# Hybrid transformer block: attention, Hyena convolution, pooling, mixture of experts

A Trainium2 kernel in Tile, and a series of changes to it. Each change is traced through the code, then its result is given.

The kernel normalises and modulates the input, projects it with ten `w_in` groups, and runs two attentions, a spectral convolution and a pooling path before the output projection and a routed mixture of experts. `Weights` streams weights through two `raw` slots, and the `ada1` weights through the `wh` and `wl` slots as well. It splits a projection weight into `hi` and `lo` tiles in two `wh` and two `wl` slots, and `mm3` multiplies the parts in three TensorE matmuls. Partway through a projection group, `mid` accumulates the `ada2` modulation rows, and `ada_fin` writes each row to `rowd`, from which later DMAs broadcast it. Generators interleave projection work with the attention loops, so the order in which Python steps them is the program order. Semaphores come from tracked reads and writes of tiles, and a tile waits at its first write until a slot of its tag is free.

## The inputs

The reference program's inputs, by name, type and shape:

~~~text
x: float32 [1, 512, 1024]
c: float32 [1, 1024]
ctx: float32 [1, 256, 1024]
c_ctx: float32 [1024]
norm1_g: float32 [1, 1024]
norm2_g: float32 [1, 1024]
ada_w: float32 [1, 1024, 6144]
ada_b: float32 [1, 6144]
w_in: float32 [1, 1024, 2560]
w_out: float32 [1, 1024, 1024]
a_lambda: float32 [1, 4, 32]
a_subln_g: float32 [1, 64]
b_rpb: float32 [1, 4, 15, 31]
pool_w: float32 [1, 4, 64, 64]
pool_scale: float32 [1, 256]
hy_short_w: float32 [1, 3, 768]
hy_short_b: float32 [1, 768]
hy_f_w1: float32 [1, 33, 64]
hy_f_b1: float32 [1, 64]
hy_f_w2: float32 [1, 64, 64]
hy_f_b2: float32 [1, 64]
hy_f_w3: float32 [1, 64, 1024]
hy_f_b3: float32 [1, 1024]
hy_skip: float32 [1, 2, 256]
router_w: float32 [1024, 16]
router_b: float32 [16]
moe_w1: float32 [1, 16, 1024, 512]
moe_w3: float32 [1, 16, 1024, 512]
moe_w2: float32 [1, 16, 512, 1024]
final_g: float32 [1024]
~~~

## The kernel

This version passes the check below. Parts that the changes do not touch are left out, as marked.

~~~python
import math
from contextlib import ExitStack
import concourse.bass as bass
import concourse.tile as tile
from concourse import mybir
from concourse._compat import with_exitstack
F32 = mybir.dt.float32
F32R = mybir.dt.float32r
I32 = mybir.dt.int32
AF = mybir.ActivationFunctionType
ALU = mybir.AluOpType
AX = mybir.AxisListType
PSUM = bass.MemoryType.PSUM
DRAM = bass.MemoryType.DRAM
S = 512
CTX = 256
D = 1024
NE = 16
EPS = 1e-6
ND, ND_LO = 2, 2
NS = NE + ND
NX = 10
NSM = 9
BIG = 1.0e30
TWO_PI_INV = 1.0 / (2.0 * math.pi)
MAGIC = 12582912.0
PI_A = 6.28125
PI_B = 0.0019350051879882812
PI_C = 3.0199159819567e-07
PI_MAX = 3.1415925
C_ID, C_ROT, C_BONE, C_ONES, C_LT = 0, 128, 256, 384, 512
C_IOTA = 640
C_TOK = 768
C_BEF = 772
C_VAL = 788
C_KEY = 796
NC_A = 812
OOB = 1024.0
HALF = 0.49609375
W_WIN = (0, 8, 24, 32)
@with_exitstack
def tile_hybrid_block(ctx, tc, ins, out):
    nc = tc.nc
    V, A, G, T, SY = nc.vector, nc.scalar, nc.gpsimd, nc.tensor, nc.sync
    def open_pool(name, side=None, space=None):
        st = ExitStack()
        kw = {"space": space} if space is not None else {"reuse_waits": "tile"}
        if side is not None:
            kw["side"] = side
        return st.enter_context(tc.tile_pool(name=name, bufs=1, **kw)), st
    def classes(pool, *sizes):
        def get(shape, dt, name, bufs=None):
            n = 4 * math.prod(shape[1:])
            for size, cnt in sizes:
                if n <= size:
                    return pool.tile(shape, dt, tag=f"c{size}", name=name, bufs=cnt)
            raise ValueError(name)
        return get
    def f(ap):
        return ap.bitcast(F32)
    def split(hi, lo, src, eng=None):
        A.copy(hi, src)
        (eng or V).tensor_sub(lo, src, f(hi))
    def mm3(ps, a, b, start, stop):
        T.matmul(ps, a[0], b[0], start=start, stop=False)
        T.matmul(ps, a[0], b[1], start=False, stop=False)
        T.matmul(ps, a[1], b[0], start=False, stop=stop)
# ... lines 68 to 73 left out
    dr = ctx.enter_context(tc.tile_pool(name="dr", bufs=1, space=DRAM))
    NRAW, NWH = 2, 2
    class Weights:
        def __init__(self, srcs, ahead=2, tags=("raw",)):
            self.srcs, self.ahead, self.tags = srcs, ahead, tags
            self.raw, self.hi, self.ld, self.n = {}, {}, {}, 0
        def load(self, upto):
            for i in range(len(self.raw), min(upto, len(self.srcs))):
                tag = self.tags[i % len(self.tags)]
                pool = rawp if tag == "raw" else wsp
                t = pool.tile([128, 2048], F32, tag=tag, name="raw", bufs=2)
                self.ld[i] = SY.dma_start(t, self.srcs[i][0])
                self.raw[i] = t
        def split(self, upto):
            for i in range(len(self.hi), min(upto, len(self.srcs))):
                self.load(i + 1)
                if not self.srcs[i][1]:
                    self.hi[i] = None
                    continue
                hi = wsp.tile([128, 2048], F32R, tag="wh", name="wh", bufs=NWH)
                lo = wsp.tile([128, 2048], F32R, tag="wl", name="wl", bufs=NWH)
                if len(self.srcs[i]) > 2:
                    self.srcs[i][2](self.raw[i])
                split(hi, lo, self.raw[i], self.srcs[i][1])
                self.hi[i] = [hi, lo]
        def next(self):
            self.n += 1
            return self.get(self.n - 1)
        def get(self, i):
            self.load(i + 1 + self.ahead)
            self.split(i + 1)
            if self.hi[i] is None:
                return self.raw[i]
            return self.hi[i]
    def behind(ins, first, sync=True):
        kind = mybir.DependencyClass.Sync if sync else mybir.DependencyClass.NoSync
        tc.add_manual_dep(ins.ins, first.ins.name, mybir.DependencyInfo(kind, mybir.DependencyReason.DATA),
                          reason="load order")
    def run(g):
        for _ in g:
            pass
    def weave_n(main, fill):
        for n in main:
            for _ in range(n):
                next(fill, None)
        run(fill)
    def weave_part(main, fill):
        for n in main:
            for _ in range(n):
                next(fill, None)
    def chain(*gs):
        for g in gs:
            yield from g
    cvec = cst.tile([128, 8, 2], F32, name="cvec")
    SY.dma_start(cvec, ins["cc"])
    ca = cst.tile([128, NC_A], F32, name="ca")
# ... lines 130 to 139 left out
    vec = cst.tile([128, ins["vec"].shape[1]], F32, name="vec")
# ... lines 141 to 146 left out
    w1s = cst.tile([33, 64], F32, name="w1s")
    G.dma_start(w1s, ins["hw1"])
    w2s = cst.tile([64, 66], F32, name="w2s")
    G.dma_start(w2s, ins["hw2"])
    epsb = cst.tile([128, 1], F32, name="epsb")
    V.memset(epsb, EPS)
    xd, cd = ins["x"], ins["ctx"]
    kspec = dr.tile([2, 2, 128, 4, 256], F32, name="kspec")
    qd = dr.tile([2, 256, 512], F32, name="qd")
    kd = dr.tile([2, 256, 768], F32, name="kd")
    bqd = dr.tile([128, 2, 512], F32, name="bqd")
    bkd = dr.tile([128, 2, 768], F32, name="bkd")
    bvd = dr.tile([768, 256], F32, name="bvd")
    avd = dr.tile([768, 256], F32, name="avd")
    mixd = dr.tile([4, 128, 2, 2, 512], F32, name="mixd")
    rowd = dr.tile([4, 1024], F32, name="rowd")
    xld = dr.tile([512, 1024], F32, name="xld")
    hld = dr.tile([512, 1024], F32, name="hld")
    psx, psx_s = open_pool("psx", None, PSUM)
    pst, pst_s = open_pool("pst", None, PSUM)
    def xbank(name, shape=(128, 512)):
        return psx.tile(list(shape), F32, tag="x", name=name, bufs=2)
    def jbank(name, shape=(128, 512)):
        return psx.tile(list(shape), F32, tag="j", name=name, bufs=2)
    def tbank(name, shape=(128, 512)):
        return pst.tile(list(shape), F32, tag="t", name=name, bufs=4)
    W1 = Weights([(ins["ada1"][c], None) for c in range(8)], ahead=5, tags=("raw", "wh", "wl"))
    htp, htp_s = open_pool("htp", "right")
    def hslot(i, shape, name):
        return htp.tile(shape, F32R, tag=f"h{i}", name=name, bufs=1)
    dftp, dftp_s = open_pool("dftp", "left")
    t1, t1_s = open_pool("t1", "right")
    def rstd_of(dst, ssq, n):
        A.activation(dst, ssq, AF.Sqrt, scale=1.0 / n, bias=epsb)
        V.reciprocal(dst, dst)
    def load_x(src, nt, first=None):
        xs = []
        for j in range(nt):
            t = t1.tile([128, 1024], F32, tag="xin", name="xin", bufs=6)
            d = SY.dma_start(t, src[j * 128:(j + 1) * 128, :])
            if first is not None:
                behind(d, first, False)
            xs.append(t)
        return xs
    def norm_x(xs):
        nt = len(xs)
        rs = t1.tile([128, nt], F32, name=f"rs{nt}")
        for j in range(nt):
            s1 = t1.tile([128, 1024], F32, tag="xsq", name="xsq", bufs=1)
            A.activation(s1, xs[j], AF.Square, accum_out=rs[:, j:j + 1])
        rstd_of(rs, rs, 1024.0)
        for j in range(nt):
            V.tensor_scalar_mul(xs[j], xs[j], rs[:, j:j + 1])
# ... lines 200 to 213 left out
    dftf = [[dftp.tile([128, 2, 4, 128], F32R, name=f"fwd{ft}{q}") for q in range(2)] for ft in range(2)]
# ... lines 215 to 225 left out
    def filters():
        p = xbank("f1", (64, 512))
        T.matmul(p, w1s, zt, start=True, stop=True)
        yield 0
        h1 = fw([64, 512], F32, "h1")
        sine(h1, p, w2s[:, 64:65])
        yield 1
        p = xbank("f2", (64, 512))
        T.matmul(p, w2s[:, 0:64], h1, start=True, stop=True)
        h2 = fw([65, 512], F32, "h2")
        V.memset(h2[64:65, :], 1.0)
        sine(h2[0:64, :], p, w2s[:, 65:66])
        yield 1
        for n in range(2):
            hh = fw([128, 4, 2, 256], F32, "hh")
            sqs = fw([128, 2, 256], F32, "sqs")
            for j in range(4):
                p = xbank("f3")
                T.matmul(p, h2[:, j * 128:(j + 1) * 128], w3s[:, n * 512:(n + 1) * 512], start=True, stop=True)
                V.tensor_tensor(hh[:, j], p.rearrange("p (a c) -> p a c", a=2),
                                dec[:, j, None, :].to_broadcast([128, 2, 256]), op=ALU.mult)
                sq = fw([128, 2, 256], F32, "sq") if j else sqs
                A.activation(sq, hh[:, j], AF.Square)
                if j:
                    V.tensor_add(sqs, sqs, sq)
                if n == 0 and j in (1, 2):
                    for q in range(2):
                        behind(G.dma_start(dftf[j - 1][q], ins["dftf"][:, j - 1, q]), W1.ld[LD_D])
# ... lines 254 to 260 left out
            yield 1
            ss = xbank("ss", (128, 256))
            for dd in range(2):
                T.matmul(ss, ones, sqs[:, dd, :], start=(dd == 0), stop=(dd == 1))
            rn = fw([128, 256], F32, "rn")
            A.activation(rn, ss, AF.Sqrt, bias=epsb)
            V.reciprocal(rn, rn)
            V.tensor_scalar_mul(rn, rn, 1.0 / 512.0)
            for ft in range(2):
                fwd = dftf[ft]
                pk = []
                for m in range(4):
                    p = xbank("fk", (128, 256))
                    for st in range(2):
                        j = (m % 2) * 2 + st
                        mm3(p, [w[:, st, m, :] for w in fwd], [w[:, j] for w in hsp["s" if m < 2 else "d"]],
                            st == 0, st == 1)
                    if m % 2 == 0:
                        t2 = fw([128, 2, 256], F32, "fk")
                        pk.append(t2)
                    V.tensor_tensor(t2[:, m % 2], p, rn, op=ALU.mult)
                    if m == 0:
# ... lines 283 to 286 left out
                G.tensor_add(k[:, 1, :], pk[1][:, 0], pk[1][:, 1])
                G.tensor_sub(k[:, 2, :], pk[0][:, 0], pk[0][:, 1])
                G.tensor_sub(k[:, 3, :], pk[1][:, 1], pk[1][:, 0])
                G.dma_start(kspec[n, ft], k)
    sl = cst.tile([128, 8, 2], F32, name="sl")
    A.activation(sl, cvec, AF.Silu)
    sl32 = htp.tile([128, 8, 32], F32, name="sl32")
    V.tensor_copy(sl32, sl[:, :, 0:1].to_broadcast([128, 8, 32]))
    pm = pst.tile([128, 16, 2], F32, tag="t", name="pm", bufs=4)
    md = cst.tile([128, 16, 2], F32, name="md")
    m1 = cst.tile([128, 8, 2], F32, name="m1")
    sel = cst.tile([34, 2], F32, name="sel")
    V.memset(sel, 0.0)
    for q in (0, 32):
        V.tensor_copy(sel[q:q + 2], ident[q:q + 2, q:q + 2])
    adr = [t1.tile([34, 256], F32, name=f"adr{i}") for i in range(2)]
    for t in adr:
        V.memset(t, 0.0)
    def ada1():
        for c in range(8):
            wv = W1.next().rearrange("p (k n) -> p k n", k=8)
            p = jbank("ad", (34, 256))
            for k in range(8):
                q = k % 2 * 32
                T.matmul(p[q:q + 2], sl[:, k, :], wv[:, k, :], start=(k < 2), stop=(k >= 6))
            r = adr[c % 2]
            A.copy(r[0:2], p[0:2])
            V.tensor_copy(r[32:34], p[32:34])
            for m in range(2):
                T.matmul(pm[:, c * 2 + m, :], r[:, m * 128:(m + 1) * 128], sel, start=True, stop=True)
            yield
        V.tensor_tensor(md, pm, adab[:, :, None].to_broadcast([128, 16, 2]), op=ALU.add)
        V.tensor_scalar_add(m1, md[:, 8:16, :], 1.0)
        V.tensor_tensor(m1, m1, n1g[:, :, None].to_broadcast([128, 8, 2]), op=ALU.mult)
    def modulate(xs, vi):
        nt = len(xs)
        n = nt * 128
        for k in range(8):
            p = tbank("xt")
            for j in range(nt):
                T.transpose(p[:, j * 128:(j + 1) * 128], xs[j][:, k * 128:(k + 1) * 128], ident)
            hf = t1.tile([128, 512], F32, tag="hf", name="hf", bufs=2)
            if vi == 0:
                hi, lo = hT[0][k // 4][:, k % 4, :], hT[1][k // 4][:, k % 4, :]
            else:
                hi, lo = hC[0][:, k, :], hC[1][:, k, :]
            A.activation(hi, p[:, :n], AF.Identity, scale=m1[:, k, vi:vi + 1], bias=md[:, k, vi:vi + 1])
            V.tensor_scalar(hf[:, :n], p[:, :n], m1[:, k, vi:vi + 1], md[:, k, vi:vi + 1], op0=ALU.mult, op1=ALU.add)
            (G if k % 2 else V).tensor_sub(lo, hf[:, :n], f(hi))
            yield
    flt = filters()
    def some(g, n):
        for _ in range(n):
            next(g, None)
# ... lines 341 to 348 left out
    xs_c = load_x(cd, 2, W1.ld[7])
    run(modulate(xs_l, 0))
    norm_x(xs_c)
    run(modulate(xs_c, 1))
    t1_s.close()
    sbank = tbank
    def ada_acc(i):
        acc = htp.tile([64, 512], F32, tag="acc", name="acc", bufs=1)
        V.memset(acc, 0.0)
        for q in range(2):
            SY.dma_start(acc[q * 32:q * 32 + 1, :], ins["adab2"][i:i + 1, q * 512:(q + 1) * 512])
        return acc
    def ada_steps(cs, ts, acc):
        p = xbank("ad2", (64, 512))
        n = len(cs) * 2
        for e in range(n):
            t = ts[e // 2][:, (e % 2) * 1024:(e % 2) * 1024 + 1024]
            w = sl32[:, cs[e // 2] * 2 + e % 2, :]
            for q in range(2):
                T.matmul(p[q * 32:q * 32 + 32], w, t[:, q * 512:(q + 1) * 512], start=(e == 0), stop=(e == n - 1))
        V.tensor_add(acc, p, acc)
    mcol = cst.tile([128, 2, 8], F32, name="mcol")
    def ada_fin(i, acc):
        for q in range(2):
            A.dma_start(rowd[i:i + 1, q * 512:(q + 1) * 512], acc[q * 32:q * 32 + 1, :])
        if i in (1, 2):
            p = xbank("rcol", (128, 4, 2))
            for k in range(4):
                T.matmul(p[:, k, :], acc[:, k * 128:(k + 1) * 128], ident[0:64, 0:64:32], start=True, stop=True)
            V.tensor_copy(mcol[:, i - 1].rearrange("p (q k) -> p k q", q=2), p)
    GS = (1, 0, 9, 7, 8, 2, 4, 6, 5, 3)
    ADA_N = {0: 2, 9: 2, 7: 2, 8: 2, 2: 2, 4: 2, 6: 2, 5: 2}
    ada_seq = [(i, c) for i in range(4) for c in range(4)]
    ada_at = {}
    srcs, at = [(ins["w_in"][GS[0]], G)], {GS[0]: 0}
    for g, nx in zip(GS, GS[1:] + (None,)):
        if nx is not None:
            at[nx] = len(srcs)
            srcs.append((ins["w_in"][nx], G))
        ada_at[g] = [ada_seq.pop(0) for _ in range(ADA_N.get(g, 0))]
        for i, c in ada_at[g]:
            at[i, c] = len(srcs)
            srcs.append((ins["ada2"][i, c], None))
    at["wo"] = len(srcs)
    def gate_w(half):
        def go(t):
            t = t.rearrange("p (k n) -> p k n", k=4)
            g = gb["g1"][:, None, half * 512:(half + 1) * 512].to_broadcast([128, 4, 512])
            V.tensor_tensor(t, t, g, op=ALU.mult)
        return go
    gb = {}
    srcs += [(ins["w_out"][half * 2 + kh], G, gate_w(half)) for kh in (1, 0) for half in range(2)]
    W2 = Weights(srcs)
    acc_of = {}
    fins = []
    def flush():
        while fins:
            ada_fin(*fins.pop())
    def mid(g, get):
        k = GS.index(g) + 1
        flush()
        if k < len(GS):
            W2.split(at[GS[k]] + 1)
        seq = list(ada_at[g])
        while seq:
            i = seq[0][0]
            cs = [c for i_, c in seq if i_ == i]
            seq = seq[len(cs):]
            if cs[0] == 0:
                flush()
                acc_of[i] = ada_acc(i)
            ada_steps(cs, [W2.get(at[i, c]) for c in cs], acc_of[i])
            if cs[-1] == 3:
                fins.append((i, acc_of[i]))
    def proj_w(g):
        w = W2.get(at[g])
        return [t.rearrange("p (k n) -> p k n", k=8) for t in w]
    def proj_T(g, with_ctx, use, get=None):
        w = proj_w(g)
        for m in range(2):
            pl = jbank("pl")
            for k in range(8):
                mm3(pl, [t[:, k, m * 128:(m + 1) * 128] for t in w], [hT[q][k // 4][:, k % 4, :] for q in range(2)],
                    k == 0, k == 7)
                if k % 2 == 1:
                    yield
            pc = None
            if with_ctx:
                pc = jbank("pc", (128, 256))
                for k in range(8):
                    mm3(pc, [t[:, k, m * 128:(m + 1) * 128] for t in w], [hC[q][:, k, :] for q in range(2)],
                        k == 0, k == 7)
                    if k % 4 == 3:
                        yield
            if m == 0:
                mid(g, get)
            use(m, pl, pc)
    def proj_N(g, use, get):
        w = proj_w(g)
        for j in range(6):
            p = jbank("pn", (128, 256))
            for k in range(8):
                a = ([hT[q][k // 4][:, k % 4, j * 128:(j + 1) * 128] for q in range(2)] if j < 4 else
# ... lines 452 to 459 left out
    def put_mix(get, kt_, src):
        if kt_ // 2 in mixt:
            m = mixt[kt_ // 2]
            split(m[:, 0, kt_ % 2], m[:, 1, kt_ % 2], src)
            return
        put.append(kt_)
        t = get([128, 2, 512], F32R, "mx")
        split(t[:, 0], t[:, 1], src)
        SY.dma_start(mixd[kt_ // 2, :, :, kt_ % 2, :], f(t[:]))
    pw_, pw_s = open_pool("pw", "right")
    pw = classes(pw_, (2048, 3), (4096, 1), (6144, 1))
    lp = cst.tile([128, 2, 32], F32, name="lp")
    lr = cst.tile([128, 4], F32, name="lr")
# ... lines 473 to 479 left out
    def use_aqk(dst, rope, scale=1.0):
        def use(m, pl, pc):
            q = pw([128, 512], F32, "aq")
            A.activation(q, pl, AF.Copy, scale=scale)
            p = sbank("rp")
            T.matmul(p, rotp, q, start=True, stop=True)
            t = pw([128, 512], F32, "at")
            V.tensor_mul(t, p, rope[:, 1, :])
# ... lines 488 to 498 left out
    def put_v(dst, get):
        def use(j, p):
            t = get([128, 256], F32, "bvs")
            (A.copy if j % 2 else V.tensor_copy)(t, p)
            SY.dma_start(dst[j * 128:(j + 1) * 128, :], t)
        return use
    def projA():
        rope = pw([128, 2, 512], F32, "rope")
        G.dma_start(rope, ins["rope"])
        yield from proj_T(1, True, use_aqk(kd, rope), pw)
        yield from proj_T(0, False, use_aqk(qd, rope, -(32 ** -0.5)), pw)
# ... lines 510 to 516 left out
    x1T = hp_.tile([128, 4, 256], F32, name="x1T")
    x2c = hp_.tile([128, 2, 512], F32, name="x2c")
    dfti = [[hp_.tile([128, 2, 2, 256], F32R, name=f"inv{par}{q}") for q in range(2)] for par in range(2)]
    vt = hw([128, 2, 4, 256], F32R, "vt")
    def short_conv(u, g, m, pl):
        hb = pw([128, 512], F32, "hb")
        A.copy(hb.rearrange("p (r c) -> p c r", r=8), pl.rearrange("p (c r) -> p c r", r=8))
        ct = g * 2 + m
        A.activation(u, hb, AF.Identity, scale=shw[:, 6 + ct:7 + ct], bias=shb[:, ct:ct + 1])
        V.scalar_tensor_tensor(u[:, 1:512], hb[:, 0:511], shw[:, ct:ct + 1], u[:, 1:512], op0=ALU.mult, op1=ALU.add)
        V.scalar_tensor_tensor(u[:, 0:511], hb[:, 1:512], shw[:, 12 + ct:13 + ct], u[:, 0:511], op0=ALU.mult,
                               op1=ALU.add)
    def tr_time(u):
        p = sbank("ut")
        uu = u.rearrange("p (s q) -> p s q", q=2)
        for j in range(4):
            T.transpose(p[:, j * 128:(j + 1) * 128], uu[:, (j % 2) * 128:(j % 2) * 128 + 128, j // 2], ident)
        return p.rearrange("p (j c) -> p j c", j=4)
    def use_v(m, pl, pc):
        u = pw([128, 512], F32, "hu")
        short_conv(u, 2, m, pl)
        p = tr_time(u)
        split(vt[:, 0, :, m * 128:(m + 1) * 128], vt[:, 1, :, m * 128:(m + 1) * 128], p)
    def use_x1(m, pl, pc):
        u = pw([128, 512], F32, "hu")
        short_conv(u, 0, m, pl)
        p = tr_time(u)
        A.copy(x1T[:, :, m * 128:(m + 1) * 128], p)
    def use_x2(m, pl, pc):
        short_conv(x2c[:, m, :], 1, m, pl)
# ... lines 547 to 550 left out
    def spectra(n, src, ys, n0, n1):
        for ft in range(2):
            fwd = dftf[ft]
            K = hw([128, 4, 256], F32, "kt")
# ... lines 555 to 589 left out
            split(y[:, 0], y[:, 1], t)
            ys.append(y)
            if ft == 1:
                yield n1 - n1 // 2
    def hyconv():
# ... lines 595 to 597 left out
        for par in range(2):
            p = xbank("pz")
            gi = dfti[par]
            for st in range(2):
                for ft in range(2):
                    for cs in range(2):
                        mm3(p[:, st * 256:(st + 1) * 256],
                            [gi[q][:, ft, cs, st * 128:(st + 1) * 128] for q in range(2)],
                            [ys[ft][:, q, par * 2 + cs, :] for q in range(2)],
                            ft == 0 and cs == 0, ft == 1 and cs == 1)
            z = hw([128, 2, 256], F32, "zz")
            V.tensor_mul(z, p.rearrange("p (s c) -> p s c", s=2), x1T[:, par * 2:par * 2 + 2, :])
# ... lines 610 to 613 left out
        for m in range(2):
            p = xbank("py")
            for par in range(2):
                for ft in range(2):
                    for cs in range(2):
                        mm3(p[:, par * 256:(par + 1) * 256],
                            [ys[ft][:, q, par * 2 + cs, m * 128:(m + 1) * 128] for q in range(2)],
                            [dfti[par][q][:, ft, cs, :] for q in range(2)],
                            ft == 0 and cs == 0, ft == 1 and cs == 1)
            o = hw([128, 512], F32, "mo")
            for par in range(2):
# ... lines 625 to 629 left out
    def proj_rest():
        yield from proj_T(7, False, use_x1, pw)
        yield from proj_T(8, False, use_x2, pw)
        yield from proj_N(2, put_v(avd, pw), pw)
# ... lines 634 to 639 left out
    NRB, NRX = 2, 1
    rb_, rb_s = open_pool("rb", "left")
    gb["g1"] = rb_.tile([128, 1024], F32, tag="gb", name="g1b", bufs=1)
    SY.dma_start(gb["g1"], rowd[0].partition_broadcast(128))
    ap_, ap_s = open_pool("ap", "left")
    aw = classes(ap_, (2048, 2), (4096, 2), (6144, 6))
    pw_, pw_s = open_pool("pc", "right")
    pw = classes(pw_, (2048, 3), (2112, 3), (4096, 2), (6144, 1))
    LAG = 2
    def attnA():
        avs = aw([128, 6, 256], F32, "av")
        SY.dma_start(avs, avd.rearrange("(j p) c -> p j c", p=128))
        tiles = [(h, qt) for h in range(4) for qt in range(4)]
        qk, ss, st = {}, {}, {}
        def load(h):
            qs = aw([96, 2, 512], F32R, "qst")
            ks = aw([96, 2, 768], F32R, "kst")
            for cmp in range(2):
                r0 = h * 64 + cmp * 32
                for i, (qi, ki) in enumerate(((0, 0), (1, 0), (0, 1))):
                    SY.dma_start(f(qs[i * 32:(i + 1) * 32, cmp, :]), qd[qi, r0:r0 + 32, :])
                    SY.dma_start(f(ks[i * 32:(i + 1) * 32, cmp, :]), kd[ki, r0:r0 + 32, :])
            qk[h] = (qs, ks)
        def scores(h, qt, cmp):
            qs, ks = qk[h]
            s = pss.tile([128, 1024], F32, tag="s", name="s", bufs=2)
            q = qs[:, cmp, qt * 128:(qt + 1) * 128]
            T.matmul(s[:, 0:512], q, ks[:, cmp, 0:512], start=True, stop=True)
            T.matmul(s[:, 512:768], q, ks[:, cmp, 512:768], start=True, stop=True)
            ss[h, qt, cmp] = s
        def av(h, qp, aT):
            po = xbank("poA", (128, 256))
            for c in range(6):
                T.matmul(po, avs[:, c, (h // 2) * 128:(h // 2 + 1) * 128], aT[:, c, :], start=(c == 0), stop=(c == 5))
            rr = slice((h % 2) * 64, (h % 2) * 64 + 64)
            A.copy(st["os"][rr, qp * 256:(qp + 1) * 256], po[rr, :])
        def soft(ti, h, qt):
            if qt == 0 and h + 1 < 4:
                load(h + 1)
            ml = cst.tile([128, 4], F32, tag="ml", name="ml", bufs=6)
            e = aw([128, 2, 768], F32, "eA")
            for cmp in range(2):
                s = ss.pop((h, qt, cmp))
                V.tensor_reduce(ml[:, cmp:cmp + 1], s[:, 0:768], axis=AX.X, op=ALU.min)
                A.activation(e[:, cmp, :], s[:, 0:768], AF.Exp, scale=-1.0, bias=ml[:, cmp:cmp + 1],
                             accum_out=ml[:, 2 + cmp:3 + cmp])
                if ti + 1 < 16:
                    scores(*tiles[ti + 1], cmp)
            l = ml[:, 2:4]
            V.reciprocal(l, l)
# ... lines 690 to 696 left out
        def outp(h, qt):
            a = prob.pop((h, qt))
            qq = qt % 2
            if qt == 0 and h % 2 == 0:
                st["os"] = aw([128, 512], F32, "oA")
            if qq == 0:
                st["aT"] = aw([128, 6, 256], F32, "aT")
            aT = st["aT"]
            for g in range(2):
                n = 4 if g == 0 else 2
                p = xbank("tA", (128, n * 128))
                for i in range(n):
                    c = g * 4 + i
                    T.transpose(p[:, i * 128:(i + 1) * 128], a[:, c * 128:(c + 1) * 128], ident)
                (A.copy if g == 0 else V.tensor_copy)(aT[:, g * 4:g * 4 + n, qq * 128:qq * 128 + 128],
                                                      p.rearrange("p (c q) -> p c q", q=128))
# ... lines 713 to 733 left out
        scores(0, 0, 1)
        for ti, (h, qt) in enumerate(tiles):
            yield from soft(ti, h, qt)
            if ti >= LAG:
                yield from outp(*tiles[ti - LAG])
        for ti in range(16 - LAG, 16):
            yield from outp(*tiles[ti])
    near = {}
    def spill_b(m, shape, name, dst):
        if m == 0:
            near[name] = rb_.tile(shape, F32R, tag="rb", name=name + "0", bufs=NRB)
            return near[name], lambda: None
        t = pw(shape, F32R, name)
        return t, lambda: A.dma_start(dst, f(t[:]))
    def use_bk(m, pl, pc):
        t, put = spill_b(m, [128, 2, 768], "bk", bkd)
        split(t[:, 0, :512], t[:, 1, :512], pl)
        split(t[:, 0, 512:], t[:, 1, 512:], pc)
        put()
    def use_bq(m, pl, pc):
        q = pw([128, 512], F32, "bq")
        A.activation(q, pl, AF.Copy, scale=-0.125)
        t, put = spill_b(m, [128, 2, 512], "bq", bqd)
        split(t[:, 0], t[:, 1], q)
        put()
    icn = pw_.tile([128, 2, 512], F32, name="icn")
    G.dma_start(icn, ins["icnt"])
    pwt = cst.tile([128, 2, 128], F32, name="pwt")
    G.dma_start(pwt, ins["poolw"])
    late = []
    def use_pool(m, pl, pc):
        PAD = 8
# ... lines 766 to 784 left out
        def fin():
            p = jbank("pp")
            T.matmul(p, pwt[:, m, :], sm, start=True, stop=True)
            o = pw([128, 512], F32, "po")
            A.activation(o.rearrange("p (c r) -> p r c", r=8), p.rearrange("p (r c) -> p r c", r=8), AF.Copy,
                         scale=psc[:, m:m + 1])
            put_mix(pw, 4 + m, o)
        late.append(fin)
    def projB():
        yield from proj_T(4, True, use_bk, pw)
        yield from proj_T(6, False, use_pool, pw)
        for i, _ in enumerate(proj_N(5, put_v(bvd, pw), pw)):
            if i in (2, 3):
                late.pop(0)()
            yield
        yield from proj_T(3, False, use_bq, pw)
        flush()
        W2.n = at["wo"]
    LQ, LT = 2, 5
    NET, NEB = 2, 5
    def attnB():
        pw_s.close()
        htp_s.close()
        rel["rt"], _s = open_pool("rt", "right")
        ctx.enter_context(_s)
        rel["r2"], rel["r2_s"] = open_pool("r2", "right")
        for g in range(2):
            mixt[g] = rel["r2"].tile([128, 2, 2, 512], F32R, tag="r2", name=f"mix{g}", bufs=2)
# ... lines 813 to 816 left out
        def bw(shape, dt, name, n):
            return bp_.tile(shape, dt, tag=name, name=name, bufs=n)
        far = [bw([128, 2, 512], F32R, "bq", 1), bw([128, 2, 768], F32R, "bk", 1)]
        bvs = [(bw([128, 6, 128], F32, "bv", 2), bw([128, 3, 128], F32, "bvx", 2)) for _ in range(2)]
        b1 = [bw([128, 4, 256], F32, "bias", 2) for _ in range(2)]
        e1 = bw([128, 4, 256], F32, "eT", NET)
        o1 = bw([128, 512], F32, "oB", 2)
        tiles = [(h, qt) for h in range(4) for qt in range(4)]
        ld, sB, st = {}, {}, {}
        def load(hp):
            if hp == 0:
                bk, bq = near["bk"], near["bq"]
            else:
                bq, bk = far
                SY.dma_start(f(bk[:]), bkd)
                SY.dma_start(f(bq[:]), bqd)
            bv, bvx = bvs[hp]
            cs_ = slice(hp * 128, hp * 128 + 128)
            SY.dma_start(bv, bvd[:, cs_].rearrange("(j p) c -> p j c", p=128))
            SY.dma_start(bvx, bvd[64:448, cs_].rearrange("(j p) c -> p j c", p=128))
            ld[hp] = (bq, bk, bv, bvx)
        def load_bias(h):
            bias = b1[h] if h < 2 else bw([128, 4, 256], F32, "bias", 2)
            SY.dma_start(bias, ins["bias"][h])
            ld["b", h] = bias
        def scores(h, qt):
            bq, bk, _, _ = ld[h // 2]
            rr = slice((h % 2) * 64, (h % 2) * 64 + 64)
            p = jbank("sB")
            w0 = W_WIN[qt] * 8
            for (o0, k0) in ((0, w0), (256, 512)):
                mm3(p[:, o0:o0 + 256], [bq[rr, q, qt * 128:(qt + 1) * 128] for q in range(2)],
                    [bk[rr, q, k0:k0 + 256] for q in range(2)], True, True)
            sB[h, qt] = p
        load(0)
# ... lines 852 to 854 left out
        for ti, (h, qt) in enumerate(tiles):
            if qt == LQ and h + 1 < 4:
                load_bias(h + 1)
            if ti == LT:
                load(1)
            if qt == 0 and h % 2 == 0:
                st["os"] = o1 if h == 0 else bw([128, 512], F32, "oB", 2)
            _, _, bv, bvx = ld[h // 2]
            bias = ld["b", h]
            p = sB.pop((h, qt))
            e = bw([128, 512], F32, "eB", NEB)
            ml = cst.tile([128, 4], F32, tag="ml", name="ml", bufs=6)
            V.tensor_sub(e[:, :256], p[:, :256], bias[:, qt, :])
# ... lines 868 to 870 left out
            V.reciprocal(ml[:, 1:2], ml[:, 1:2])
            A.activation(e, e, AF.Copy, scale=ml[:, 1:2])
            yield 1
            if ti + 2 < 16:
                scores(*tiles[ti + 2])
            yield 1
            qq = qt % 2
            if qq == 0:
                st["eT"] = e1 if ti == 0 else bw([128, 4, 256], F32, "eT", NET)
            eT = st["eT"]
            p = xbank("tB")
            for i in range(4):
                T.transpose(p[:, i * 128:(i + 1) * 128], e[:, i * 128:(i + 1) * 128], ident)
            (A.copy if ti % 2 else V.tensor_copy)(eT[:, :, qq * 128:qq * 128 + 128],
                                                  p.rearrange("p (c q) -> p c q", q=128))
            if qq == 1:
                yield 1
                qp = qt // 2
                po = xbank("poB", (128, 256))
                for i in range(2):
                    T.matmul(po, bv[:, 4 + i, :], eT[:, 2 + i, :], start=(i == 0), stop=False)
                for q2 in range(2):
                    qt_ = qp * 2 + q2
                    for i in range(2):
                        vv_ = bv[:, (0 if qt_ == 0 else 2) + i, :] if qt_ in (0, 3) else bvx[:, qt_ - 1 + i, :]
                        T.matmul(po[:, q2 * 128:(q2 + 1) * 128], vv_, eT[:, i, q2 * 128:(q2 + 1) * 128], start=False,
                                 stop=(q2 == 1 and i == 1))
                rr = slice((h % 2) * 64, (h % 2) * 64 + 64)
                A.copy(st["os"][rr, qp * 256:(qp + 1) * 256], po[rr, :])
            if qt == 3 and h % 2 == 1:
                put_mix(None, 2 + h // 2, st["os"])
        flush()
    def load_mix(pool, g):
        mixt[g] = pool.tile([128, 2, 2, 512], F32R, name=f"mix{g}")
        SY.dma_start(f(mixt[g][:]), mixd[g])
# ... lines 906 to 908 left out
    RATE = 0.8
    acc_ = 0.0
    for n in attnA():
        acc_ += n * RATE
        while acc_ >= 1:
            acc_ -= 1
            next(fillB, None)
# ... lines 916 to 921 left out
    xl = [wd_.tile([128, 1024], F32, name=f"xl{j}") for j in range(4)]
    rw = wd_.tile([128, 8, 16], F32, name="rw")
    n2b = wd_.tile([128, 1024], F32, name="n2b")
    def wo_unit(w, half, j, kh, ks):
        p = psb.tile([128, 512], F32, tag="w", name="pw", bufs=4)
        for k in ks:
            mt = mixt[kh * 2 + k // 2]
            mm3(p, [mt[:, q, k % 2, j * 128:(j + 1) * 128] for q in range(2)],
                [w[q].rearrange("p (k n) -> p k n", k=4)[:, k, :] for q in range(2)], k == ks[0], k == ks[-1])
        xv = xl[j][:, half * 512:(half + 1) * 512]
        V.tensor_add(xv, p, xv)
    w2 = []
# ... lines 934 to 966 left out
    def brow(i, name):
        t = we([128, 1024], F32, name)
        SY.dma_start(t, rowd[i].partition_broadcast(128))
        return t
    lg = rt_.tile([128, 4, 16], F32, name="lg")
    rs2 = rt_.tile([128, 4], F32, name="rs2")
# ... lines 973 to 977 left out
    b16 = rt_.tile([128, 16], F32, name="b16")
# ... lines 979 to 981 left out
    rw2 = rt_.tile([128, 8, 16], F32, name="rw2")
# ... lines 983 to 986 left out
    def rlogit(j, half):
        p = psb.tile([128, 512], F32, tag="w", name="tH", bufs=4)
# ... lines 989 to 1028 left out
    exw = rt_.tile([128, 1], F32, name="exw")
# ... lines 1030 to 1034 left out
    MB = {"ohp": ("x", 4), "xT": ("x", 4), "ysb": ("y", 2), "yhi": ("x", 4), "hsum": ("x", 4), "hs": ("hs", 2), "hx": ("hx", 2)}
    def mp(shape, dt, name):
        tag, n = MB[name]
        return mo_.tile(shape, dt, tag=tag, name=name, bufs=n)
    def small(shape, name, dt=F32):
        return rs_.tile(shape, dt, name=name)
# ... lines 1041 to 1063 left out
    def ranks(dst, src, n, nm):
        t = small([128, n, 4, 2, 4], "rk" + nm)
        o = src[:, :, None, :].to_broadcast([128, n, 4, 4])
        m = src[:, :, :, None].to_broadcast([128, n, 4, 4])
        V.tensor_tensor(t[:, :, :, 0, :], o, m, op=ALU.is_equal)
        V.tensor_tensor(t[:, :, :, 1, :], o, m, op=ALU.is_gt)
        V.tensor_tensor(t[:, :, :, 0, :], t[:, :, :, 0, :], bef[:, None].to_broadcast([128, n, 4, 4]), op=ALU.mult)
        V.tensor_reduce(dst, t.rearrange("p n m a b -> p (n m) (a b)"), axis=AX.X, op=ALU.add)
# ... lines 1072 to 1081 left out
    M = small([128, 4, 16], "r_M")
# ... lines 1083 to 1131 left out
    def spread(ohp, q_, r_, msk, k4, nt):
        o = V.tensor_tensor(ohp[:, k4], iota[:, None, :].to_broadcast([128, 4, 128]),
                        r_[:, k4, None].to_broadcast([128, 4, 128]), op=ALU.is_equal)
        V.tensor_tensor(msk[:, k4], iota[:, None, 0:nt].to_broadcast([128, 4, nt]),
                        q_[:, k4, None].to_broadcast([128, 4, nt]), op=ALU.is_equal)
        return o
# ... lines 1138 to 1152 left out
    oht = [mo_.tile([128, 8, i + 1, NS], F32R, name=f"oht{i}") for i in range(2)]
    msk = mo_.tile([128, 8, NS], F32, name="msk")
# ... lines 1155 to 1161 left out
    NXG = 2
# ... lines 1163 to 1169 left out
    xgs = [mo_.tile([128, 1024], F32, tag="xg", name=f"xg{i}", bufs=NXG) for i in range(NXG)]
# ... lines 1171 to 1173 left out
    def gather(xg, tix, rows=128):
        return G.indirect_dma_start(out=xg[0:rows], out_offset=None, in_=hld[:, :],
                                    in_offset=bass.IndirectOffsetOnAxis(ap=tab["ids"][0:rows, 0, tix:tix + 1], axis=0),
                                    bounds_check=511, oob_is_err=False)
# ... lines 1178 to 1225 left out
    NRQ = 5
    RQ = [(rc_, "rq", NRQ)] * NRQ
    ring = ([(r2_, "r2a", 2)] * 2 + [(rb_, "rb", NRB)] * NRB + [(rx_, "rx", NRX)] * NRX +
            [(rawp, "raw", NRAW)] * NRAW + [(r2_, "r2", 2)] * 2 + RQ + W4)
    NS_ = len(ring)
    def ring_tile(i, name, dt=F32):
        pool, tag, n = ring[i % NS_]
        return pool.tile([128, 2048], dt, tag=tag, name=name, bufs=n)
    mw = ins["moe_w"]
    mwr = mw.rearrange("e c p n -> (e c p) n")
    g2b = rb_.tile([128, 1024], F32, tag="gb", name="g2b", bufs=1)
    SY.dma_start(g2b, rowd[3].partition_broadcast(128))
    def x_prep(xg, get, small=False):
        r = 64 if small else 128
        xT = get([128, 8, r], F32, "xT")
        for g in range(2):
            p = psm.tile([128, 4, r], F32, tag="tp", name="tpx", bufs=2)
# ... lines 1243 to 1250 left out
    def R(key, ins):
        rec.setdefault(key, ins)
        return ins
    def mm(st, ps, k, w, nk, key="-", pair=True):
        x = st["x"]
        if not st["small"]:
# ... lines 1257 to 1263 left out
    def up(st, c, w):
        if c == 0:
            tag, n = st.get("pt", ("h", 2))
            st["ph"] = psm.tile([128, 2, 512], F32, tag=tag, name="h", bufs=n)
        st["x"] = st["xT"]
        wv = k4v(w)
        for i in range(4):
            mm(st, st["ph"][:, c % 2, :], (c // 2) * 4 + i, wv[:, i, :], 8)
# ... lines 1272 to 1286 left out
    def act_t(st, get):
        r = 64 if st["small"] else 128
        p = psm.tile([128, 4, r], F32, tag="tp", name="tph", bufs=2)
# ... lines 1290 to 1295 left out
    def py_halves():
        pds["a"] = psm.tile([128, 2, 512], F32, tag="y", name="y", bufs=1)
        pds["p"] = psm.tile([128, 2, 512], F32, tag="h", name="pd", bufs=2)
        pds["b"] = psm.tile([128, 2, 512], F32, tag="h", name="y", bufs=2)
    def down(st, c, w, k_=None):
        if k_ in byc:
# ... lines 1302 to 1304 left out
            elif c == 4:
                p = psm.tile([128, 2, 512], F32, tag="y", name="y", bufs=1)
                st["py"] = [p[:, 0], psm.tile([128, 512], F32, tag="tp", name="y1", bufs=2)]
        elif c == 4:
            p = psm.tile([128, 2, 512], F32, tag="y", name="y", bufs=1)
# ... lines 1310 to 1339 left out
    AHEAD = 3
    LAST = 2
# ... lines 1342 to 1361 left out
    def paced(ins):
        if len(flight) >= 3:
            tc.add_manual_dep(ins.ins, flight[-3].ins.name,
                              mybir.DependencyInfo(mybir.DependencyClass.Sync, mybir.DependencyReason.DATA),
                              reason="loads in flight")
        flight.append(ins)
    CHAINS = (
# ... lines 1369 to 1373 left out
    H = [slice(0, 512), slice(512, 1024)]
    byc = chunks[-4:]
    pds = {}
    def cuts(k):
        n = LAST if k == chunks[-1] else 1
        return [slice(i * 512 // n, (i + 1) * 512 // n) for i in range(n)]
# ... lines 1380 to 1396 left out
    def load_next():
        n = len(raws)
        kl = chunks[n]
        raws[kl] = ring_tile(n, "mw")
        ld0 = len(flight)
        load_w(raws[kl], *kl)
        if LP <= n < NS_:
            behind(flight[ld0], put3)
    LP = 9
    def ensure(k, i):
        while k not in raws or (len(raws) < len(chunks) and
                                (len(raws) < NS_ or last_use[chunks[len(raws) - NS_]] < i)):
            load_next()
    sts = [{"small": t[2]} for t in tiles]
    prepped = [0]
    def prep_next():
        k = prepped[0]
        if k < len(tiles):
            sts[k]["xT"] = x_prep(xgs[k % NXG], mp, tiles[k][2])
            if k + NXG < len(tiles):
                gather(xgs[k % NXG], tiles[k + NXG][3], rows_of(k + NXG))
            prepped[0] += 1
            if prepped[0] == len(tiles):
                dense_oh()
    NDN = 2
    dup = mo_.tile([128, 2, 64], F32, name="dup")
# ... lines 1423 to 1425 left out
    def dense_ids():
        for i in range(NDN):
            st, tix = sts[len(tiles) - NDN + i], tiles[len(tiles) - NDN + i][3]
            if st["small"]:
                t_ = small([128, 1], "d_t")
                V.tensor_copy(t_, ids[:, 0, tix:tix + 1])
                p = psm.tile([128, 1], F32, tag="tp", name="dup", bufs=2)
# ... lines 1433 to 1436 left out
    def dense_oh():
        t = mo_.tile([128, NDN, 512], F32R, tag="xg", name="ohd", bufs=NXG)
        for i in range(NDN):
            ohd.append(t[:, i])
            for j in range(4):
                V.tensor_scalar(ohd[i][:, j * 128:(j + 1) * 128], iota, float(128 * j), idf[:, i:i + 1], op0=ALU.add,
                                op1=ALU.is_equal)
    def dense_y(st, get, n, cs):
        if n == 0:
            st["yd"] = [get([64, 1024], F32, "ysb"), get([128, 1024], F32R, "yhi")]
# ... lines 1447 to 1455 left out
    def delta(j, i, n):
        if i == 0:
            if (j, n) in ((3, 0), (0, 1)):
                pds[j, n] = psm.tile([128, 512], F32, tag="tp", name="pd", bufs=2)
            elif (j, n) in ((2, 0), (1, 1)):
                pds[j, n] = pds["ab"[n]][:, 1]
            else:
                if (j, n) == (2, 1):
                    pds["p"] = psm.tile([128, 2, 512], F32, tag="y", name="pd", bufs=1)
# ... lines 1465 to 1505 left out
    r0 = [cst.tile([128, 2], F32, name=f"xr{j}") for j in range(4)]
# ... lines 1507 to 1541 left out
    with tc.If(nxv > 0):
        ov_, ov_s = open_pool("over", "left")
        def ow(shape, dt, name):
            return ov_.tile(shape, dt, tag=name, name=name, bufs=1)
# ... lines 1546 to 1565 left out
        for nm, val in (("i", vid), ("g", vg)):
            o_ = ow([128, 8, val.shape[2], NX], F32R, "ox" + nm)
            p = psm.tile([128, val.shape[2], NX], F32, tag="tp", name="px" + nm, bufs=2)
# ... lines 1569 to 1666 left out
def _layout(inp):
# ... lines 1668 to 1682 left out
    vec[:, 50] = np.tile(g["a_subln_g"][0], 2)
# ... lines 1684 to 1727 left out
def kernel(**inputs):
# ... lines 1729 to 1736 left out
    for name, a in data.items():
        arrays[f"in_{name}_dram"] = a
        aps[name] = nc.dram_tensor(f"in_{name}_dram", a.shape, _mybir.dt.from_np(a.dtype), kind="ExternalInput").ap()
    o = nc.dram_tensor("out_0_dram", (S, D), _mybir.dt.from_np(_np.dtype("float32")), kind="ExternalOutput").ap()
# ... lines 1741 to 1746 left out
~~~

## The check

Each version is built for the chip and then run in the instruction-level simulator with its race detector on. The run must end, and the outputs must be finite and agree with the reference within bounds. A version can fail by a data race (a PSUM bank conflict among them), a semaphore race, a deadlock, NaN or inf, wrong values, a read of memory that it has not written, or a refusal by the build. The simulator fills memory that was never written with NaN and refuses most reads of bytes that still belong to an earlier tile. Tile gives a tile its slot at its first write; tiles of one tag take their slots in the order in which the code first writes them, while other ready work may be reordered; a deadlock over slots is found when the kernel is built.

## Change 1, to the kernel above

~~~diff
--- before.py
+++ after.py
@@ -290,8 +290,6 @@
                 G.dma_start(kspec[n, ft], k)
     sl = cst.tile([128, 8, 2], F32, name="sl")
     A.activation(sl, cvec, AF.Silu)
-    sl32 = htp.tile([128, 8, 32], F32, name="sl32")
-    V.tensor_copy(sl32, sl[:, :, 0:1].to_broadcast([128, 8, 32]))
     pm = pst.tile([128, 16, 2], F32, tag="t", name="pm", bufs=4)
     md = cst.tile([128, 16, 2], F32, name="md")
     m1 = cst.tile([128, 8, 2], F32, name="m1")
@@ -352,32 +350,29 @@
     run(modulate(xs_c, 1))
     t1_s.close()
     sbank = tbank
-    def ada_acc(i):
-        acc = htp.tile([64, 512], F32, tag="acc", name="acc", bufs=1)
-        V.memset(acc, 0.0)
-        for q in range(2):
-            SY.dma_start(acc[q * 32:q * 32 + 1, :], ins["adab2"][i:i + 1, q * 512:(q + 1) * 512])
+    def ada_acc(get, i):
+        acc = get([128, 1024], F32, "acc") if get else htp.tile([128, 1024], F32, tag="acc", name="acc", bufs=1)
+        G.memset(acc, 0.0)
+        SY.dma_start(acc[0:1, :], ins["adab2"][i:i + 1, :])
         return acc
-    def ada_steps(cs, ts, acc):
-        p = xbank("ad2", (64, 512))
-        n = len(cs) * 2
-        for e in range(n):
-            t = ts[e // 2][:, (e % 2) * 1024:(e % 2) * 1024 + 1024]
-            w = sl32[:, cs[e // 2] * 2 + e % 2, :]
-            for q in range(2):
-                T.matmul(p[q * 32:q * 32 + 32], w, t[:, q * 512:(q + 1) * 512], start=(e == 0), stop=(e == n - 1))
-        V.tensor_add(acc, p, acc)
+    def ada_step(t, acc, c):
+        for k in range(2):
+            V.scalar_tensor_tensor(acc, t[:, k * 1024:(k + 1) * 1024], sl[:, c * 2 + k, 0:1], acc, op0=ALU.mult,
+                                   op1=ALU.add)
     mcol = cst.tile([128, 2, 8], F32, name="mcol")
     def ada_fin(i, acc):
         for q in range(2):
-            A.dma_start(rowd[i:i + 1, q * 512:(q + 1) * 512], acc[q * 32:q * 32 + 1, :])
+            p = jbank("mr", (1, 512))
+            T.matmul(p, ones[:, 0:1], acc[:, q * 512:(q + 1) * 512], start=True, stop=True)
+            V.tensor_copy(acc[0:1, q * 512:(q + 1) * 512], p)
+        A.dma_start(rowd[i:i + 1, :], acc[0:1, :])
         if i in (1, 2):
-            p = xbank("rcol", (128, 4, 2))
-            for k in range(4):
-                T.matmul(p[:, k, :], acc[:, k * 128:(k + 1) * 128], ident[0:64, 0:64:32], start=True, stop=True)
-            V.tensor_copy(mcol[:, i - 1].rearrange("p (q k) -> p k q", q=2), p)
+            p = jbank("rcol", (128, 8))
+            for k in range(8):
+                T.transpose(p[:, k:k + 1], acc[0:1, k * 128:(k + 1) * 128], ident[0:1, 0:1])
+            V.tensor_copy(mcol[:, i - 1], p)
     GS = (1, 0, 9, 7, 8, 2, 4, 6, 5, 3)
-    ADA_N = {0: 2, 9: 2, 7: 2, 8: 2, 2: 2, 4: 2, 6: 2, 5: 2}
+    ADA_N = {1: 1, 0: 1, 9: 1, 7: 2, 8: 2, 2: 2, 4: 2, 6: 2, 5: 2, 3: 1}
     ada_seq = [(i, c) for i in range(4) for c in range(4)]
     ada_at = {}
     srcs, at = [(ins["w_in"][GS[0]], G)], {GS[0]: 0}
@@ -389,6 +384,10 @@
         for i, c in ada_at[g]:
             at[i, c] = len(srcs)
             srcs.append((ins["ada2"][i, c], None))
+    rest = [(i, c) for i, c in ada_seq]
+    for i, c in rest:
+        at[i, c] = len(srcs)
+        srcs.append((ins["ada2"][i, c], None))
     at["wo"] = len(srcs)
     def gate_w(half):
         def go(t):
@@ -409,16 +408,12 @@
         flush()
         if k < len(GS):
             W2.split(at[GS[k]] + 1)
-        seq = list(ada_at[g])
-        while seq:
-            i = seq[0][0]
-            cs = [c for i_, c in seq if i_ == i]
-            seq = seq[len(cs):]
-            if cs[0] == 0:
+        for i, c in ada_at[g]:
+            if c == 0:
                 flush()
-                acc_of[i] = ada_acc(i)
-            ada_steps(cs, [W2.get(at[i, c]) for c in cs], acc_of[i])
-            if cs[-1] == 3:
+                acc_of[i] = ada_acc(None, i)
+            ada_step(W2.get(at[i, c]), acc_of[i], c)
+            if c == 3:
                 fins.append((i, acc_of[i]))
     def proj_w(g):
         w = W2.get(at[g])
@@ -790,6 +785,10 @@
                          scale=psc[:, m:m + 1])
             put_mix(pw, 4 + m, o)
         late.append(fin)
+    a2 = lambda i: [(ins["ada2"][i, c], None) for c in range(4)]
+    ad = a2(0) + a2(1) + a2(2) + a2(3)
+    wo = [(ins["w_out"][half * 2 + kh], G) for kh in (1, 0) for half in range(2)]
+    pin = lambda g: [(ins["w_in"][g], G)]
     def projB():
         yield from proj_T(4, True, use_bk, pw)
         yield from proj_T(6, False, use_pool, pw)
@@ -800,6 +799,7 @@
         yield from proj_T(3, False, use_bq, pw)
         flush()
         W2.n = at["wo"]
+    R0, RK = 0, 1
     LQ, LT = 2, 5
     NET, NEB = 2, 5
     def attnB():
@@ -874,6 +874,13 @@
             if ti + 2 < 16:
                 scores(*tiles[ti + 2])
             yield 1
+            if rest and ti >= R0 and ti % RK == 0:
+                i, c = rest.pop(0)
+                if c == 0:
+                    acc_of[i] = ada_acc(lambda s, d, n: bw(s, d, n, 1), i)
+                ada_step(W2.get(at[i, c]), acc_of[i], c)
+                if not rest:
+                    fins.append((i, acc_of[i]))
             qq = qt % 2
             if qq == 0:
                 st["eT"] = e1 if ti == 0 else bw([128, 4, 256], F32, "eT", NET)
~~~

The change moves the `ada2` products from TensorE matmuls to VectorE accumulation finished by a ones-column matmul, appends a second `ada2` list `rest` to `srcs`, and steps through it in `attnB`. Two things are to be checked: whether every `W2.get(at[i, c])` finds needed `raw`, `wh` and `wl` slots free of tiles with pending reads, and whether each `rowd` row is complete before its `partition_broadcast` read.

`ada_seq` holds 16 pairs and the new `ADA_N` sums to 16, so `ada_seq.pop(0)` empties the list before `rest` copies it. `rest` is empty: `at["wo"]` stays 26 and the block in `attnB` is never entered. An `ada2` source has `None` as engine and uses only a `raw` slot. `mid` takes indices in `srcs` order. `load(i + 1 + self.ahead)` queues tile i + 2, which waits for the readers of tile i, and those need nothing of tile i + 2. `wh` and `wl` hold the current and next `w_in` group, two slots each.

At every `c == 0`, `flush()` finishes the old `acc` before the next `G.memset` takes its one slot. `ada_fin` fills row 0 with two copies, then one `A.dma_start` writes the whole `rowd` row. Rows 0, 1 and 2 are written inside `mid(7)`, `mid(2)` and `mid(6)`, the calls whose opening `flush()` wrote them under the old `ADA_N`. `mid` contains no `yield`, so no reader slips between. Groups 7, 2 and 6 use no `pc`, so one of the two `j` banks stays free for `mr` and `rcol`. Row 3 is written by the `flush()` after group 3 in `projB`, ahead of `W2.n = at["wo"]` and the `rowd[3]` broadcast further down.

Verdict: it passes the check.

Result: the version passed the check.

## Change 2, to the kernel above

~~~diff
--- before.py
+++ after.py
@@ -397,7 +397,7 @@
             V.tensor_tensor(t, t, g, op=ALU.mult)
         return go
     gb = {}
-    srcs += [(ins["w_out"][half * 2 + kh], G, gate_w(half)) for kh in (1, 0) for half in range(2)]
+    srcs += [(ins["w_out"][half * 2 + kh], V, gate_w(half)) for kh in (1, 0) for half in range(2)]
     W2 = Weights(srcs)
     acc_of = {}
     fins = []
~~~

The change moves the subtraction that forms the `lo` part of each `w_out` weight in `Weights.split` from GpSimd to VectorE. Two things are to be checked: whether the wait for a free `wl` slot at this place in VectorE's order depends on no later VectorE work, and whether the subtraction reads the raw tile after `gate_w` has scaled it and `hi` after `A.copy`.

`Weights.split` takes `hi` and `lo` as a pair from `wh` and `wl`, `NWH = 2` slots each, so the tags turn over in step. The subtraction reads `f(hi)`, so it follows `A.copy(hi, src)`, which has already had to obtain a `wh` slot from an earlier weight. In `mm3` that weight's `lo` is read either as `b[1]`, before the last use of `b[0]`, or as `a[1]`, one matmul after the last use of `a[0]`. That matmul adds to the same PSUM tile from operands already in SBUF. What remains of the `wl` wait is TensorE work alone. `lo` takes its slot at the subtraction, its first write, so a ready `V.tensor_add(xv, p, xv)` is free to go ahead of it.

`self.srcs[i][2](self.raw[i])` stands before `split`. `gate_w` multiplies the raw tile on VectorE, `A.copy` waits for that write, and the subtraction waits for `A.copy`. The chain leaves VectorE and returns, so the scaled tile and `hi` are both complete when `lo` is formed, without leaning on VectorE's own program order.

Verdict: it passes the check.

Result: the version passed the check.

## Change 3, to the kernel above

~~~diff
--- before.py
+++ after.py
@@ -380,7 +380,7 @@
     ADA_N = {0: 2, 9: 2, 7: 2, 8: 2, 2: 2, 4: 2, 6: 2, 5: 2}
     ada_seq = [(i, c) for i in range(4) for c in range(4)]
     ada_at = {}
-    srcs, at = [(ins["w_in"][GS[0]], G)], {GS[0]: 0}
+    srcs, at = [(ins["w_in"][GS[0]], V)], {GS[0]: 0}
     for g, nx in zip(GS, GS[1:] + (None,)):
         if nx is not None:
             at[nx] = len(srcs)
~~~

The change moves the `lo` subtraction for the first `w_in` source, `GS[0]`, from GpSimd to VectorE. Two things are to be checked: whether the `wl` slot it writes, shared with `W1`, is released without needing VectorE work queued behind the subtraction, and whether `projA`'s first `mm3` matmuls read `hi` and `lo` only after `A.copy` and the subtraction have written them.

`W1` deals eight sources over `tags=("raw", "wh", "wl")`, so sources 2 and 5 fill the two `wl` slots, and the first `lo` of `W2` is the third `wl` tile. Only the matmuls of `ada1` read those sources. They need their DMA, `sl`, and a `j` bank freed by `A.copy(r[0:2], p[0:2])` and `V.tensor_copy(r[32:34], p[32:34])` of an earlier source. `m1` is formed after all eight sources, `modulate` reads it, and `run(modulate(xs_l, 0))` stands above the line that builds `W2`. All the VectorE work behind the release therefore precedes the subtraction and reads nothing of `W2`. The `raw` load of index 2 waits for the subtraction, which does not wait for that load.

`proj_w(1)` calls `W2.get(0)`, and `split(1)` emits `A.copy(hi, src)`, then `V.tensor_sub(lo, src, f(hi))`. The copy waits for the DMA and the subtraction for the copy. `mm3` reads `a[0]` in two matmuls and `a[1]` in the third, each tracked behind its writer, so both parts are written when read.

Verdict: it passes the check.

Result: the version passed the check.

## Change 4, on top of change 2

~~~diff
--- before.py
+++ after.py
@@ -649,7 +649,7 @@
     def attnA():
         avs = aw([128, 6, 256], F32, "av")
         SY.dma_start(avs, avd.rearrange("(j p) c -> p j c", p=128))
-        tiles = [(h, qt) for h in range(4) for qt in range(4)]
+        tiles = [(hp * 2 + i, qt) for hp in range(2) for qt in range(4) for i in range(2)]
         qk, ss, st = {}, {}, {}
         def load(h):
             qs = aw([96, 2, 512], F32R, "qst")
~~~

The change reorders `tiles` in `attnA` so that the two heads of a pair alternate within each `qt`. Two things are to be checked: whether the `qst` and `kst` slots taken by `load(h + 1)` can be freed while both heads of the pair still have scores to issue, and whether `st["aT"]` holds both query tiles of one head when `av` reads it.

`tiles` now starts (0,0), (1,0), (0,1), (1,1). `load(1)` runs in step 0 and `load(2)` already in step 1. The two `c4096` slots hold `qst` of heads 0 and 1 until the scores of tiles 6 and 7, so head 2's `qst` waits. The six `c6144` slots go in order to `av`, `kst` 0, `kst` 1, `e` 0, `kst` 2, `e` 1. The probabilities stay in `e` until `outp`, two tiles later: a separate 768-column `aw` tile would be `c4096`, and `qst` 0 and 1 hold both of those slots. The transposes of `outp(0, 0)` free `e` 0, and `e` 2 takes its slot.

Next in line is `aT`. `e` 1 and `e` 2 leave only by transposes into `x` banks, and both `x` banks hold `tA` tiles waiting to be copied into `aT`. The three `kst` tiles need later scores. Those need `s` banks that step 3's `Exp` frees by writing `e` 3, queued behind `aT`. The circle is closed.

`st["aT"]` is also wrong: `outp(1, 0)` replaces head 0's tile before `outp(0, 1)` fills it. The build meets the deadlock before any value exists.

Verdict: it deadlocks.

Result: the version deadlocked.

~~~text
DeadlockException: Deadlock detected!
Tile acc_2236 (needed by I-2237, InstMemset from kernel.py::357) is waiting for a slot of tag 'acc' (without tag= or offset=, a tile's tag is its name) of pool 'htp' (bufs=1); all of that tag's slots are held by acc_1609.
Tile raw_2004 (needed by I-2005, InstDMACopy from kernel.py::85) is waiting for a slot of tag 'raw' (without tag= or offset=, a tile's tag is its name) of pool 'rawp' (bufs=2); all of that tag's slots are held by raw_1617, raw_2002.
Tile qst_1881 (needed by I-1883, InstDMACopy from kernel.py::660) is waiting for a slot of tag 'c4096' of pool 'ap' (bufs=2); all of that tag's slots are held by qst_1824, qst_1844.
Tile ad2_2008 (needed by I-2009, InstMatmult from kernel.py::368) is waiting for a slot of tag 'x' of pool 'psx' (bufs=2); all of that tag's slots are held by tA_1947, tA_1966.
[cut]
~~~

## Change 5, to the kernel above

~~~diff
--- before.py
+++ after.py
@@ -372,10 +372,11 @@
         for q in range(2):
             A.dma_start(rowd[i:i + 1, q * 512:(q + 1) * 512], acc[q * 32:q * 32 + 1, :])
         if i in (1, 2):
-            p = xbank("rcol", (128, 4, 2))
-            for k in range(4):
-                T.matmul(p[:, k, :], acc[:, k * 128:(k + 1) * 128], ident[0:64, 0:64:32], start=True, stop=True)
-            V.tensor_copy(mcol[:, i - 1].rearrange("p (q k) -> p k q", q=2), p)
+            p = xbank("rcol", (128, 8))
+            for k in range(8):
+                q = k // 4 * 32
+                T.transpose(p[:, k:k + 1], acc[q:q + 1, k % 4 * 128:k % 4 * 128 + 128], ident[q:q + 1, q:q + 1])
+            V.tensor_copy(mcol[:, i - 1], p)
     GS = (1, 0, 9, 7, 8, 2, 4, 6, 5, 3)
     ADA_N = {0: 2, 9: 2, 7: 2, 8: 2, 2: 2, 4: 2, 6: 2, 5: 2}
     ada_seq = [(i, c) for i in range(4) for c in range(4)]
~~~

The change replaces the four strided-identity matmuls that turn `acc` into `mcol` with eight single-row transposes taken from partitions 0 and 32. Two things are to be checked: whether each transpose's `acc` and `ident` slices form legal operands at partition `q` and leave the other columns of `rcol` intact, and whether column `k` of `p` matches the order of `mcol[:, i - 1]`.

`q = k // 4 * 32` is 0 for `k` 0 to 3 and 32 for `k` 4 to 7. Both are legal start partitions, and `ident[q:q + 1, q:q + 1]` is a diagonal element. The `acc` slice is the stationary operand, so four transposes use the row tile at 0 and four the row tile at 32. Each writes one fp32 column on all 128 partitions of `p`, which is a single PSUM bank.

The Trainium skill's TensorE page says that matmuls on different row groups run concurrently, starting about 4 ns apart. Its PSUM page says that two row tiles must not write the same bank and quadrant at once and that software must order them. The transposes for `k = 3` and `k = 4` are neighbours on `T`. They write columns 3 and 4, no data passes between them, and no line makes the second wait for the first to end. Their writes collide; at one column the page gives silently wrong sums on the chip.

The column order is right: partition `q` holds features from `q // 32 * 512`, so column `k` starts at feature `k * 128`, as `mcol[:, i - 1]` expects. The copy still reads a bank with unordered writers.

Verdict: it fails with a data race.

Result: the version failed with a data race.

~~~text
PsumBankConflict: PSUM bank conflict (core 0): PE WRITE(rcol_1599) and the earlier PE WRITE(rcol_1599) both use PSUM bank 0, partitions 0-31, and nothing orders them: the earlier instruction is PE instruction #798 and engine PE is only synchronized with PE instructions through #722. PSUM collision: two Tensor Engine matmuls from different row tiles (stationary operands at SBUF partitions 0 and 32, tiling mode 32x128) write the same PSUM bank quadrant (partitions 0-127 and 0-127) without ordering. The PE array runs different row tiles of one tiling mode concurrently; on trn2 this is NRT error 1004 (PSUM_COLLISION) at 4 or more fp32 columns per matmul and silently wrong sums at 1-2 columns. Order the two with a semaphore wait, or put them on different banks. (neuron-cc's scheduler fences such pairs, in a pass concourse does not run; Tile serializes the accesses to each PSUM bank.)
[cut]
~~~
